# A change to a kernel

A Trainium2 kernel in Tile. Each change is traced through the code before it is run; then its result is given, and at the end why.

## The inputs

From the reference program:

~~~python
D_MODEL = 1024
BATCH = 1
SEQ = 128
DEPTH = 1
DEC_BATCH = 1
DEC_SEQ = 1024
PAST_LEN = 256
GRID_W = 64
MIX_W = D_MODEL
FOURIER_W = MIX_W // 2
FOURIER_HEADS = 4
FOURIER_HD = FOURIER_W // FOURIER_HEADS
GLA_DV_W = MIX_W - FOURIER_W
GLA_DK_W = GLA_DV_W // 2
GLA_HEADS = 4
DV = GLA_DV_W // GLA_HEADS
DK = GLA_DK_W // GLA_HEADS
GATE_RANK = 16
GATE_TEMP = 16.0
CHUNK = 64
D_FF = 11 * D_MODEL // 4
EPS = 1e-6
POS_BASE = 10000.0
S_F = FOURIER_W
S_Q = S_F + GLA_DK_W
S_K = S_Q + GLA_DK_W
S_V = S_K + GLA_DV_W
S_AF = S_V + GATE_RANK
S_AB = S_AF + GATE_RANK
IN_COLS = S_AB + GLA_DV_W
kernel_name = "hymba_fnet_gla_convffn_diffusion_step"
_first_inputs = setup_inputs
_narrow_inputs = setup_inputs
~~~

The reference program's inputs, by name, type and shape:

~~~text
x_prompt: float32 [1, 128, 1024]
x_sample: float32 [1, 1024, 1024]
state_gla: float32 [1, 1, 2, 4, 64, 128]
c: float32 [1, 1024]
c_ctx: float32 [1024]
g_pre_mix: float32 [1, 1024]
g_post_mix: float32 [1, 1024]
g_pre_ffn: float32 [1, 1024]
g_post_ffn: float32 [1, 1024]
w_ada: float32 [1, 1024, 6144]
b_ada: float32 [1, 6144]
w_in: float32 [1, 1024, 2080]
w_gate_f: float32 [1, 16, 256]
b_gate_f: float32 [1, 256]
w_gate_b: float32 [1, 16, 256]
b_gate_b: float32 [1, 256]
g_gla: float32 [1, 128]
w_out: float32 [1, 1024, 1024]
w_up: float32 [1, 1024, 5632]
conv_w: float32 [1, 3, 5632]
conv_b: float32 [1, 5632]
w_down: float32 [1, 2816, 1024]
~~~

## The kernel

This version passes the check below. Parts that the changes do not touch are left out, as marked.

~~~python
import math
from collections import deque
from contextlib import ExitStack
import numpy as np
import concourse.bass as bass
import concourse.mybir as mybir
import concourse.tile as tile
F32 = mybir.dt.float32
F32R = mybir.dt.float32r
BF16 = mybir.dt.bfloat16
I32 = mybir.dt.int32
AF = mybir.ActivationFunctionType
ALU = mybir.AluOpType
PSUM = bass.MemoryType.PSUM
DRAM = bass.MemoryType.DRAM
P = 128
D = 1024
KT = D // P
NT = 9
NG = 3
GT = 3
GN = GT * P
HEADS = 4
DFF = 2816
NK = DFF // P
EPS = 1e-6
IN_COLS = 2080
C_F, C_Q, C_K, C_V, C_A, C_G = 0, 512, 768, 1024, 1536, 1568
NV = C_G - C_V
ROWS_A = 68
WR, WB, HB, DB, UB = 6, 5, 10, 3, 3
ZSHARE, ASHARE = 4, 2
_ = None
ORDER = [3, _, _, 0, _, _, _, _, 0, 1, 1, _, 2, 2, 0, 0, 1, 1, 2, 2, 0, 0, 1, 1, 2, 2]
ORDER_END = 14
CW_ROWS = 88
YK, GK = 3, 5
XI, LI, FN = 7, 4, 8
class Background:
    def __init__(self):
        self.queue = deque()
    def add(self, gen):
        self.queue.append(gen)
    def tick(self, n=1):
        while n > 0 and self.queue:
            try:
                next(self.queue[0])
                n -= 1
            except StopIteration:
                self.queue.popleft()
    def drain(self):
        while self.queue:
            self.tick()
def steps(nk, ni, tail=2):
    tail = min(tail, nk)
    for k in range(nk - tail):
        for i in range(ni):
            yield k, i
    for i in range(ni):
        for k in range(nk - tail, nk):
            yield k, i
class K:
    def __init__(self, tc, io, outs):
        self.tc = tc
        self.nc = tc.nc
        self.io = io
        self.outs = outs
        self.st = tc.nc.scalar
        self.nw = 0
        self.bg = Background()
        self.slow = Background()
    def hi(self, out, src, eng="a"):
        nc = self.nc
        if eng == "a":
            nc.scalar.copy(out, src)
        elif eng == "p":
            nc.gpsimd.tensor_scalar(out, src, 1.0, 0.0, op0=ALU.mult, op1=ALU.add)
        else:
            nc.vector.tensor_copy(out, src)
    def lo(self, out, src, hi, eng="v"):
        e = self.nc.vector if eng == "v" else self.nc.gpsimd
        e.tensor_tensor(out=out, in0=src, in1=hi.bitcast(F32), op=ALU.subtract)
    def wsplit(self, wh, wl, w, share):
        self.nw += 1
        self.split(wh, wl, w, el="p" if self.nw % share == 0 else "v")
    def split(self, out_hi, out_lo, src, eh="a", el="v"):
        self.hi(out_hi, src, eh)
        self.lo(out_lo, src, out_hi, el)
    def mm3(self, out, ah, al, bh, bl, first, last):
        mm = self.nc.tensor.matmul
        mm(out, ah, bh, start=first, stop=False)
        mm(out, ah, bl, start=False, stop=False)
        mm(out, al, bh, start=False, stop=last)
    def rstd(self, pool, ss, n, scale):
        nc = self.nc
        r = pool.tile([P, n], F32, tag="rstd", name="rstd", bufs=4)
        nc.vector.tensor_scalar(r, ss, scale, EPS, op0=ALU.mult, op1=ALU.add)
        nc.gpsimd.tensor_tensor(out=r, in0=r, in1=self.neghalf[:, :n], op=ALU.pow)
        return r
    def run(self):
        tc, nc, io = self.tc, self.nc, self.io
        pool = lambda es, name, **kw: es.enter_context(tc.tile_pool(name=name, reuse_waits="tile", **{"bufs": 1, **kw}))
        with ExitStack() as es:
# ... lines 104 to 106 left out
            dram = lambda n, w: [self.dr.tile([P, w], F32, name=f"{n}{t}") for t in range(NT)]
            self.d_x1 = dram("dx1_", D)
            self.d_gz, self.d_o, self.d_q = (dram(n, 512) for n in ("dgz", "do", "dq"))
            self.d_zf = self.dr.tile([P, NT, 512], F32, name="dzf")
            self.d_g = self.dr.tile([4, D], F32, name="dgates")
            self.constants()
            self.d_y = self.dr.tile([P, HEADS, NT * P], F32, name="dy")
            emid = ExitStack()
            self.mid = pool(emid, "mid", side="right")
            epm = ExitStack()
            self.pm = pool(epm, "psm", bufs=4, space=PSUM)
            egb, ega, edc = ExitStack(), ExitStack(), ExitStack()
            self.gb = pool(egb, "glab")
            self.ga = pool(ega, "glaa")
            def swap():
                ega.close()
                self.dc = pool(edc, "dftc")
            self.swap = swap
            with ExitStack() as e1:
                self.zw = pool(e1, "zw", side="right")
                self.pz = pool(e1, "psz", bufs=4, space=PSUM)
                self.ada_setup()
                self.gla_setup()
                first = self.ada_first()
                next(first)
                self.slow.add(self.ada_rest())
                self.zmm(0, first)
                for g in range(1, NG):
                    self.zmm(g)
                self.slow.drain()
            self.bg.drain()
            with ExitStack() as e2:
                self.dp = pool(e2, "dft", side="right")
                self.pd = pool(e2, "psd", bufs=4, space=PSUM)
                self.pu, self.utag = self.pm, "m"
                self.Sb = self.S
                for t in (8, 7, 6):
                    self.bg.add(self.final(t, self.gb))
                self.dft()
                self.bg.drain()
            edc.close()
            egb.close()
# ... lines 149 to 157 left out
            for g in (2, 1, 0):
                if g:
                    for t in (3 * g - 1, 3 * g - 2, 3 * g - 3):
                        self.bg.add(self.final(t, self.ob))
                else:
                    self.bg.add(self.norm2(2))
                self.out_mm(g)
            eoa.close()
# ... lines 166 to 174 left out
    def constants(self):
        nc, c, io = self.nc, self.c, self.io
        self.rc = c.tile([16, P], F32, name="rc")
        self.ra = c.tile([49, P], F32, name="ra")
        rows = lambda a: a.rearrange("o (r p) -> (o r) p", p=P)
        ba = rows(io["b_ada"])
        nc.sync.dma_start(self.rc[0:8, :], io["c_ctx"].rearrange("(r p) -> r p", p=P))
        nc.scalar.dma_start(self.rc[8:16, :], rows(io["c"]))
        self.ident = c.tile([P, P], F32, name="ident")
        nc.sync.dma_start(self.ident, io["k_ident"])
        self.late = [(self.ra[0:16, :], ba[0:16]), (self.ra[16:32, :], ba[24:40]),
                     (self.ra[32:40, :], rows(io["g_pre_mix"])), (self.ra[40:48, :], rows(io["g_pre_ffn"])),
                     (self.ra[48:49, :], io["g_gla"])]
        self.neghalf = c.tile([P, 4], F32, name="neghalf")
        nc.gpsimd.memset(self.neghalf, -0.5)
        self.cw = c.tile([P, 4, 44], F32, name="cw")
        self.cols = c.tile([P, 49], F32, name="cols")
        self.AB = c.tile([P, 2, 2, 2, KT], F32, name="AB")
    def gla_setup(self):
        nc, io, ga, gb, mid = self.nc, self.io, self.ga, self.gb, self.mid
        self.d0 = ga.tile([P, HEADS, P + 1], F32, name="d0")
        nc.vector.memset(self.d0, 1.0)
        nc.vector.memset(self.d0[:, :, 0:1], 0.0)
        self.maskf = gb.tile([P, P], I32, name="maskf")
        self.dbl = gb.tile([P, P], F32, name="dbl")
        self.sgn = ga.tile([P, 2], F32, name="sgn")
        nc.gpsimd.memset(self.sgn[0:64, 0:1], 1.0 / 16)
        nc.gpsimd.memset(self.sgn[0:64, 1:2], -1.0 / 16)
        nc.gpsimd.memset(self.sgn[64:128, 0:1], -1.0 / 16)
        nc.gpsimd.memset(self.sgn[64:128, 1:2], 1.0 / 16)
        self.ones = ga.tile([P, 1], F32, name="ones")
        nc.gpsimd.memset(self.ones, 1.0)
        self.zh = ga.tile([P, GN], F32R, name="zh")
        self.zl = ga.tile([P, GN], F32R, name="zl")
        nc.gpsimd.memset(self.zh.bitcast(F32)[0:64], 0.0)
        nc.gpsimd.memset(self.zh.bitcast(F32)[0:1], 1.0)
        nc.gpsimd.memset(self.zl.bitcast(F32)[0:64], 0.0)
        self.sk = [mid.tile([P, HEADS, P], F32, name=f"sk{t}") for t in range(1, NT)]
        self.sk.insert(0, None)
        self.fac = [mid.tile([P, 3, HEADS], F32, name=f"fac{t}") for t in range(NT)]
        self.S = mid.tile([P, HEADS, P], F32, name="S")
        self.wg = ga.tile([P, HEADS, P], F32, tag="E", name="wg")
        nc.gpsimd.memset(self.wg, 0.0)
    def gla_loads(self):
        nc, io, ga, wg = self.nc, self.io, self.ga, self.wg
        for o, s in ((0, "f"), (1, "b")):
            hs = slice(64 * o, 64 * o + 64)
            for base in (64, 96):
                nc.sync.dma_start(wg[base + 16 * o:base + 16 + 16 * o, :, hs],
                                  io["w_gate_" + s].rearrange("o r (h d) -> (o r) h d", d=64))
            nc.sync.dma_start(wg[0:1, :, hs], io["b_gate_" + s].rearrange("o (h d) -> o h d", d=64))
        self.wgh = ga.tile([P, HEADS, P], F32R, name="wgh")
        self.wgl = ga.tile([P, HEADS, P], F32R, name="wgl")
        self.split(self.wgh, self.wgl, wg)
        nc.sync.dma_start(self.maskf, io["k_mask"])
        nc.sync.dma_start(self.dbl, io["k_dbl"])
        nc.sync.dma_start(self.S, io["k_state"])
    def wtile(self, n=512, first=False):
        zw = self.zw
        if first:
            tag = ("kt", "qh", "ql", "kh", "kl", "ah", "al", "wr")[self.nw % 8]
            w = (zw if tag == "wr" else self.gb).tile([P, n], F32, tag=tag, name="wr", bufs=WR if tag == "wr" else 2)
        else:
            w = zw.tile([P, n], F32, tag="wr", name="wr", bufs=WR)
        wh = zw.tile([P, n + 32 if n > 512 else n], F32R, tag="wh", name="wh", bufs=WB)
        wl = zw.tile([P, 512], F32R, tag="wl", name="wl", bufs=WB)
        return w, wh, wl
    def ada_setup(self):
        nc, c, io, zw = self.nc, self.c, self.io, self.zw
        self.load_pc(zw)
        ps = self.pm.tile([P, 512], F32, tag="m", name="ps_c")
        nc.tensor.transpose(ps[:, :16], self.rc, self.ident[:16, :16])
        sc = zw.tile([P, 2, KT], F32, name="sc")
        nc.scalar.activation(sc, ps[:, :16].rearrange("p (s k) -> p s k", s=2), AF.Silu)
        self.sil = st = zw.tile([P, 4 * KT + P], F32R, name="st")
        nc.gpsimd.memset(st.bitcast(F32), 0.0)
        for s in range(2):
            nc.scalar.copy(st[:, s:4 * KT:4], sc[:, s, :])
        for s in range(2):
            nc.vector.tensor_tensor(out=st[:, 2 + s:4 * KT:4], in0=sc[:, s, :],
                                    in1=st[:, s:4 * KT:4].bitcast(F32), op=ALU.subtract)
        self.sel = zw.tile([4, 2], F32, name="sel")
        nc.scalar.dma_start(self.sel, io["k_sel"])
    def ada_half(self, col, res):
        nc, zw = self.nc, self.zw
        first = col < 2 * D
        early = col % D == 0 and first
        acc = (self.pz if early else self.pm).tile([P, 512], F32, tag="z" if early else "m", name="ada")
        for k in range(KT):
            w, wh, wl = self.wtile(first=first)
            nc.sync.dma_start(w, self.io["w_ada"][0, k * P:(k + 1) * P, col:col + 512])
            self.wsplit(wh, wl, w, 1 << 30 if first else ASHARE)
            nc.tensor.matmul(acc, self.sil[:, 4 * k:4 * k + P], wh, start=k == 0, stop=False)
            nc.tensor.matmul(acc, self.sil[:, 4 * k:4 * k + P], wl, start=False, stop=k == KT - 1)
            if k < KT - 1:
                yield
        r = zw.tile([4, 512], F32, tag="adar", name="adar", bufs=1)
        nc.scalar.copy(r, acc[0:4, :])
        res.append(r)
    def modulate(self, which, base, n, bcol, gcol):
        nc = self.nc
        ks = slice(4 * n, 4 * n + 4)
        for what in (1, 0):
            res = []
            yield from self.ada_half(base + what * D + n * 512, res)
            pp = self.pm.tile([P, 512], F32, tag="m", name="ps_col")
            for k in range(4):
                nc.tensor.matmul(pp[:, 2 * k:2 * k + 2], res[0][:, k * P:k * P + P], self.sel, start=True, stop=True)
            pc = pp[:, :8].rearrange("p (k s) -> p s k", s=2)
            for s in range(2):
                o = self.AB[:, which, 1 - what, s, ks]
                b = bcol + 8 * what + 4 * n
                nc.vector.tensor_tensor(out=o, in0=pc[:, s, :], in1=self.cols[:, b:b + 4], op=ALU.add)
                if what:
                    nc.vector.scalar_tensor_tensor(o, o, 1.0, self.cols[:, gcol + 4 * n:gcol + 4 * n + 4],
                                                   op0=ALU.add, op1=ALU.mult)
            yield
    def gate(self, i, p):
        nc, io, zw = self.nc, self.io, self.zw
        for n in range(2):
# ... lines 295 to 297 left out
            gq, gb = (zw.tile([2, 512], F32, tag=n, name=n, bufs=1) for n in ("gq", "gb"))
            nc.sync.dma_start(gq, io["g_post_ffn" if i else "g_post_mix"][:, o:o + 512].to_broadcast([2, 512]))
            nc.sync.dma_start(gb, io["b_ada"][:, p * D + o:p * D + o + 512].to_broadcast([2, 512]))
            pp = self.pm.tile([P, 512], F32, tag="m", name="ps_g")
# ... lines 302 to 306 left out
    def ada_first(self):
        nc = self.nc
        for n in range(2):
            for i, _ in enumerate(self.modulate(0, 0, n, 0, 32)):
# ... lines 311 to 313 left out
                if n == 0 and i == LI:
                    for dst, src in self.late:
                        nc.sync.dma_start(dst, src)
                    ps = self.pm.tile([P, 512], F32, tag="m", name="ps_c")
# ... lines 318 to 324 left out
    def ada_rest(self):
        nc, io = self.nc, self.io
        cwr = io["conv_w"].rearrange("o j (k p) -> (o j k) p", p=P)
        cr = [self.zw.tile([CW_ROWS, P], F32, tag="stg", name=f"cr{i}", bufs=2) for i in range(2)]
# ... lines 329 to 331 left out
        for i in range(2):
            ps = self.pm.tile([P, 512], F32, tag="m", name="ps_cw")
# ... lines 334 to 340 left out
    def load_gates(self, i, pool):
        nc = self.nc
        self.G = []
        for s in range(2):
            g = pool.tile([P, D], F32, name=f"G{s}")
            nc.sync.dma_start(g, self.d_g[2 * i + s:2 * i + s + 1, :].to_broadcast([P, D]))
            self.G.append(g)
    def normalise(self, x):
        nc = self.nc
        junk = self.hx.tile([P, D], BF16, tag="junk", name="junk", bufs=1)
        ss = self.hx.tile([P, 1], F32, tag="ss", name="ss", bufs=4)
        nc.scalar.activation(junk, x, AF.Square, accum_out=ss)
        return self.rstd(self.hx, ss, 1, 1.0 / D)
    def to_h(self, xs, g, which, pool, tag, k, hp):
        nc = self.nc
        pp = pool.tile([P, 512], F32, tag=tag, name="ps_x")
# ... lines 357 to 359 left out
        hk = hp.tile([P, GN], F32R, tag="hh", name="hh", bufs=nb)
        lk = hp.tile([P, GN], F32R, tag="hl", name="hl", bufs=nb)
        raw = self.hx.tile([P, GN], F32, tag="hraw", name="hraw", bufs=2)
        A = self.AB[:, which, 0]
        B = self.AB[:, which, 1]
# ... lines 365 to 367 left out
        self.split(hk, lk, raw, eh="p")
        return hk, lk
    def load_pc(self, pool):
        self.pc = pool.tile([P, 512], F32, name="pc")
        self.nc.sync.dma_start(self.pc, self.io["k_pc"])
    def xtile(self, t, pool, x):
        nc, io = self.nc, self.io
# ... lines 375 to 379 left out
        if t < 3 and pool is self.zw:
            pr = self.gb.tile([P, 512], F32, tag=("at", "kv")[i], name="pr", bufs=1)
        else:
            pr = pool.tile([P, 512], F32, tag="pr", name="pr", bufs=1)
# ... lines 384 to 388 left out
    def xload(self, g):
        nc = self.nc
        self.xs = xs = []
        for t in range(3 * g, 3 * g + 3):
            x = self.hx.tile([P, D], F32, tag="x", name="x", bufs=3)
            self.xtile(t, self.zw, x)
            r = self.normalise(x)
            nc.vector.tensor_scalar(x, x, r, None, op0=ALU.mult)
            xs.append(x)
    def xprep(self, g):
        self.hnext = []
        for k in range(KT):
            self.hnext.append(self.to_h(self.xs, g, 0, self.pm, "m", k, self.hx))
            yield
    def zmm(self, g, first=None):
        nc, io, zw, ga, gb = self.nc, self.io, self.zw, self.ga, self.gb
        w_in = io["w_in"][0]
        self.h = h = self.hnext
        def weights(col, n):
            cache = {}
            def get(k):
                if k not in cache:
                    w, wh, wl = self.wtile(n)
                    nc.sync.dma_start(w, w_in[k * P:(k + 1) * P, col:col + n])
                    if n > 512:
                        self.hi(wh[:, :n], w)
                        self.lo(wl, w[:, :512], wh[:, :512])
                        self.lo(wh[:, n:], w[:, 512:], wh[:, 512:n])
                    else:
                        self.wsplit(wh, wl, w, ZSHARE)
                    cache[k] = (wh, wl)
                    return cache[k], True
                return cache[k], False
            return get
        def tick(new):
            if new:
                self.bg.tick()
                self.slow.tick()
        acc = [self.pz.tile([P, 512], F32, tag="z", name="zv") for _ in range(4)]
        get = weights(C_V, NV)
        v = [None] * 3
        for k, i in steps(KT, 4):
# ... lines 431 to 452 left out
            else:
                vh = gb.tile([P, 512], F32R, tag="vh", name="vh", bufs=3)
                vl = gb.tile([P, 512], F32R, tag="vl", name="vl", bufs=3)
# ... lines 456 to 460 left out
        def run(order):
            for i in order:
                if callable(i):
                    i()
                elif i is not None:
                    next(gl[i])
                yield
# ... lines 468 to 472 left out
        acc = [self.pz.tile([P, GN], F32, tag="z", name="zqk") for _ in range(4)]
        get = weights(C_Q, 512)
        for k, i in steps(KT, 4):
# ... lines 476 to 479 left out
            if k == KT - 1:
                if i == 0:
                    qk += [ga.tile([P, HEADS, GN], F32, tag=f"qk{j}", name=f"qk{j}") for j in range(2)]
# ... lines 483 to 493 left out
        for name, col in (("f", C_F), ("g", C_G)):
# ... lines 495 to 497 left out
            acc = [self.pz.tile([P, 512], F32, tag="z", name="zt") for _ in range(3)]
            get = weights(col, 512)
            for k, i in steps(KT, 3):
# ... lines 501 to 509 left out
                if name == "g":
                    st = zw.tile([P, 512], F32, tag="stg", name="stg", bufs=2)
                    nc.scalar.activation(st, acc[i], AF.Silu)
                    self.st.dma_start(self.d_gz[t], st)
                else:
                    st = zw.tile([P, 512], F32, tag="stg", name="stf", bufs=2)
                    nc.scalar.copy(st, acc[i])
                    self.st.dma_start(self.d_zf[:, t, :], st)
    def decays(self):
        nc = self.nc
        self.u = u = self.ga.tile([P, 3, HEADS, P + 1], F32, tag="u", name="u")
        nc.gpsimd.memset(u[:, :, :, 0:1], 0.0)
        la = u[:, :, :, 1:]
        tiles = lambda a: a.rearrange("p (i t) -> p i t", i=3)
        y = self.ga.tile([P, 3, HEADS, P], F32, tag="qk1", name="y")
        for h in range(HEADS):
            py = self.pm.tile([P, GN], F32, tag="m", name="ps_y")
            self.mm3(py, self.wgh[:, h, :], self.wgl[:, h, :], self.zh, self.zl, True, True)
            nc.scalar.activation(la[:, :, h, :], tiles(py), AF.Abs)
            nc.vector.tensor_scalar(y[:, :, h, :], tiles(py), 0.0, None, op0=ALU.min)
        nc.scalar.activation(la, la, AF.Exp, scale=-1.0)
        nc.scalar.activation(la, la, AF.Ln, bias=self.ones)
        nc.vector.tensor_tensor(out=la, in0=y, in1=la, op=ALU.subtract)
        yield
    def gla(self, t, dec, qk, v):
        nc = self.nc
        i = t % 3
        ts = slice(i * P, (i + 1) * P)
        H3 = [P, HEADS, P]
        def tmp(tag, dt=F32, bufs=2):
            gp = self.ga if tag in ("E", "ep") else self.gb
            return gp.tile(H3, dt, tag=tag, name=tag, bufs=bufs)
        def bc(col, rows=slice(0, P)):
            n = rows.stop - rows.start
            return col[rows, :, None].to_broadcast([n, HEADS, P])
        fl = lambda a: a.rearrange("p h d -> p (h d)")
        cs = self.ga.tile([P, HEADS, P + 1], F32, tag="cs", name="cs", bufs=1)
        nc.vector.tensor_tensor_scan(cs.rearrange("p h t -> p (h t)"), self.d0.rearrange("p h t -> p (h t)"),
                                     self.u[:, i].rearrange("p h t -> p (h t)"), 0.0, op0=ALU.mult, op1=ALU.add)
        f, b = slice(0, 64), slice(64, 128)
        Rf, Rb, T = cs[:, :, 64], cs[:, :, 63], cs[:, :, P]
        E = tmp("E", bufs=1)
        nc.vector.tensor_tensor(out=E[f], in0=cs[f, :, 1:], in1=bc(Rf, f), op=ALU.subtract)
        nc.vector.tensor_tensor(out=E[b], in0=cs[b, :, 0:P], in1=bc(Rb, b), op=ALU.subtract)
        ep = tmp("ep", bufs=1)
        nc.scalar.activation(ep, E, AF.Exp, scale=self.sgn[:, 0:1])
        nc.scalar.activation(E, E, AF.Exp, scale=self.sgn[:, 1:2])
        fac = self.fac[t]
        nc.vector.tensor_copy(fac[f, 0, :], Rf[f])
        nc.vector.tensor_copy(fac[b, 1, :], Rb[b])
        nc.vector.tensor_tensor(out=fac[f, 1, :], in0=T[f], in1=Rf[f], op=ALU.subtract)
        nc.vector.tensor_tensor(out=fac[b, 0, :], in0=T[b], in1=Rb[b], op=ALU.subtract)
        nc.vector.tensor_copy(fac[:, 2, :], T)
        nc.scalar.activation(fac, fac, AF.Exp, scale=1.0 / 16)
        yield
        q = ep
        nc.gpsimd.tensor_tensor(out=q, in0=qk[0][:, :, ts], in1=ep, op=ALU.mult)
        kt = tmp("kt")
        nc.vector.tensor_tensor(out=kt, in0=qk[1][:, :, ts], in1=E, op=ALU.mult)
        qh, ql, kh, kl = (tmp(n, F32R) for n in ("qh", "ql", "kh", "kl"))
        self.split(qh, ql, q)
        self.split(kh, kl, kt)
        if t > 0:
            self.st.dma_start(self.d_q[t], fl(q))
        yield
        pf = self.pm.tile(H3, F32, tag="m", name="ps_f")
        pb = self.pm.tile(H3, F32, tag="m", name="ps_b")
        for h in range(HEADS):
            for pp, r in ((pf, f), (pb, b)):
                self.mm3(pp[:, h, :], kh[r, h, :], kl[r, h, :], qh[r, h, :], ql[r, h, :], True, True)
        at = tmp("at", bufs=1)
        nc.scalar.copy(at, pb)
        nc.vector.copy_predicated(at, self.maskf[:, None, :].to_broadcast(H3), pf)
        nc.gpsimd.tensor_tensor(out=at, in0=at, in1=self.dbl[:, None, :].to_broadcast(H3), op=ALU.mult)
        ah, al = tmp("ah", F32R), tmp("al", F32R)
        self.split(ah, al, at)
        yield
        pk = self.pm.tile(H3, F32, tag="m", name="ps_k")
        for h in range(HEADS):
            nc.tensor.transpose(pk[:, h, :], kt[:, h, :], self.ident)
        kth, ktl = tmp("kth", F32R, 1), tmp("ktl", F32R, 1)
        self.split(kth, ktl, pk)
        yield
        vh, vl = v[i]
        po = self.pm.tile(H3, F32, tag="m", name="ps_o")
        for h in range(HEADS):
            s = slice(h * P, (h + 1) * P)
            self.mm3(po[:, h, :], ah[:, h, :], al[:, h, :], vh[:, s], vl[:, s], True, True)
        if t < NT - 3:
            o, kv = tmp("at", bufs=1), tmp("kv", bufs=1)
        else:
            x = self.hx.tile([P, D], F32, tag="x", name="ox", bufs=3).rearrange("p (j h d) -> p j h d", j=2, h=HEADS)
            o, kv = x[:, 0], x[:, 1]
        nc.scalar.copy(o, po)
        self.st.dma_start(self.d_o[t], fl(o))
        yield
        pv = self.pm.tile(H3, F32, tag="m", name="ps_v")
        for h in range(HEADS):
            s = slice(h * P, (h + 1) * P)
            self.mm3(pv[:, h, :], kth[:, h, :], ktl[:, h, :], vh[:, s], vl[:, s], True, True)
        nc.vector.tensor_tensor(out=kv, in0=pv, in1=bc(fac[:, 1, :]), op=ALU.mult)
        if t == 0:
            self.st.dma_start(self.outs[2], kv)
        else:
            sk, S = self.sk[t], self.S
            nc.scalar.copy(sk[b], kv[b])
            nc.gpsimd.tensor_tensor(out=sk[f], in0=S[f], in1=bc(fac[:, 0, :], f), op=ALU.mult)
            if t < NT - 1:
                nc.gpsimd.tensor_tensor(out=S[f], in0=S[f], in1=bc(fac[:, 2, :], f), op=ALU.mult)
                nc.gpsimd.tensor_tensor(out=S[f], in0=S[f], in1=kv[f], op=ALU.add)
        yield
    def backward(self, t):
        nc = self.nc
        b = slice(64, 128)
        bc = lambda col: col[b, :, None].to_broadcast([64, HEADS, P])
        sk, fac, S = self.sk[t], self.fac[t], self.Sb
        if t > 1:
            self.Sb = n = self.mid.tile([P, HEADS, P], F32, tag="Sb", name="Sb", bufs=2)
            nc.gpsimd.tensor_tensor(out=n[b], in0=S[b], in1=bc(fac[:, 2, :]), op=ALU.mult)
            nc.gpsimd.tensor_tensor(out=n[b], in0=n[b], in1=sk[b], op=ALU.add)
        nc.gpsimd.tensor_tensor(out=sk[b], in0=S[b], in1=bc(fac[:, 0, :]), op=ALU.mult)
    def dft_constants(self):
        nc, io, dc = self.nc, self.io, self.dc
        def const(src, shape, name):
            raw = self.zw.tile(shape, F32, tag="wr", name=name + "r", bufs=WR)
            nc.sync.dma_start(raw, src)
            h = dc.tile(shape, F32R, name=name + "h")
            l = dc.tile(shape, F32R, name=name + "l")
            self.split(h, l, raw)
            return h, l
        self.ce, self.co = [], []
        self.csp = const(io["k_csp"], [P, P], "csp")
        yield
        self.cd = const(io["k_cd"], [P, 2, P], "cd")
        yield
        for lst, src, n, m in ((self.ce, "k_cse", "ce", 2), (self.co, "k_cso", "co", 4)):
            for t in range(m):
                lst.append(const(io[src][t], [P, 512], f"{n}{t}"))
                yield
    def dft(self):
        nc, io, dp = self.nc, self.io, self.dp
        H3 = [P, HEADS, P]
        def psum(shape):
            return self.pd.tile(shape, F32, tag="d", name="ps_d")
        csp, cd, ce, co = self.csp, self.cd, self.ce, self.co
        def tmp(tag, dt=F32R, bufs=2):
            return dp.tile(H3, dt, tag=tag, name=tag, bufs=bufs)
        def load(h):
            z = dp.tile([P, 8, P], F32, tag="zs", name="zs", bufs=2)
            nc.sync.dma_start(z, self.d_zf[:, 1:, h * P:(h + 1) * P])
            return z
        z = tmp("e", F32)
        eh, el = tmp("eh"), tmp("el")
        zs = [load(0), load(1)]
        nc.sync.dma_start(z.rearrange("p h d -> p (h d)"), self.d_zf[:, 0, :])
        zh, zl = eh, el
        self.split(zh, zl, z)
        pa = psum(H3)
        for h in range(HEADS):
            self.mm3(pa[:, h, :], zh[:, h, :], zl[:, h, :], csp[0], csp[1], True, True)
        abh, abl = tmp("abh"), tmp("abl")
        self.split(abh, abl, pa)
        pp, pq = psum([P, HEADS, 66]), psum([P, HEADS, 64])
        self.mm3(pp, cd[0][:, 0, :], cd[1][:, 0, :], abh[:, :, 0:66], abl[:, :, 0:66], True, True)
        self.mm3(pq, cd[0][:, 1, :], cd[1][:, 1, :], abh[:, :, 64:128], abl[:, :, 64:128], True, True)
        qs = dp.tile([P, HEADS, 64], F32, tag="qs", name="qsp", bufs=2)
        nc.scalar.copy(qs, pq)
        yp = dp.tile(H3, F32, tag="ys", name="yp", bufs=2)
        nc.vector.tensor_copy(yp[:, :, 0:65:64], pp[:, :, 0:65:64])
        nc.vector.tensor_tensor(out=yp[:, :, 1:64], in0=pp[:, :, 1:64], in1=qs[:, :, 1:64], op=ALU.subtract)
        nc.vector.tensor_tensor(out=yp[:, :, 127:64:-1], in0=pp[:, :, 1:64], in1=qs[:, :, 1:64], op=ALU.add)
        self.st.dma_start(self.d_y[:, :, 0:P], yp)
        pend = None
        def second(h, odd, ah, al, y):
            half = slice(256, 512)
            ps = psum([P, 512])
            self.mm3(ps[:, :256], cd[0][:, 0, :], cd[1][:, 0, :], ah[:, :256], al[:, :256], True, True)
            self.mm3(ps[:, half], cd[0][:, 1, :], cd[1][:, 1, :], ah[:, half], al[:, half], True, True)
            pp = ps[:, :256]
            if not odd:
                ny = psum([P, 2])
                self.mm3(ny, cd[0][:, 0, :], cd[1][:, 0, :], ah[:, 256:258], al[:, 256:258], True, True)
            qs = dp.tile([P, 256], F32, tag="qs", name="qs", bufs=2)
            nc.scalar.copy(qs, ps[:, half])
            if odd:
                nc.vector.tensor_tensor(out=y[:, 1:512:2], in0=pp[:, 0:256], in1=qs, op=ALU.subtract)
                nc.vector.tensor_tensor(out=y[:, 1023:512:-2], in0=pp[:, 0:256], in1=qs, op=ALU.add)
                self.st.dma_start(self.d_y[:, h, P:], y)
            else:
                nc.vector.tensor_copy(y[:, 0:1], pp[:, 0:1])
                nc.vector.tensor_copy(y[:, 512:513], ny[:, 0:1])
                nc.vector.tensor_tensor(out=y[:, 2:512:2], in0=pp[:, 1:256], in1=qs[:, 1:256], op=ALU.subtract)
                nc.vector.tensor_tensor(out=y[:, 1022:512:-2], in0=pp[:, 1:256], in1=qs[:, 1:256], op=ALU.add)
        for h in range(HEADS):
            z = zs[h]
            if h in (1, 2):
                zs.append(load(h + 1))
            y = dp.tile([P, 1024], F32, tag="ys", name="ys", bufs=2)
            for odd in range(2):
                m = co if odd else ce
                e = tmp("e", F32)
                (nc.vector if odd else nc.gpsimd).tensor_tensor(out=e, in0=z[:, 0:4, :], in1=z[:, 4:8, :],
                                        op=ALU.subtract if odd else ALU.add)
                if not odd:
                    f = tmp("ee", F32, 1)
                    for p, op in enumerate((ALU.add, ALU.subtract)):
                        nc.vector.tensor_tensor(out=f[:, 2 * p:2 * p + 2], in0=e[:, 0:2], in1=e[:, 2:4], op=op)
                    e = f
                eh, el = tmp("eh"), tmp("el")
                self.split(eh, el, e)
                pa = psum([P, 512])
                ah = dp.tile([P, 512], F32R, tag="abh", name="abh", bufs=2)
                al = dp.tile([P, 512], F32R, tag="abl", name="abl", bufs=2)
                if odd:
                    for t in range(4):
                        self.mm3(pa, eh[:, t, :], el[:, t, :], *m[t], t == 0, t == 3)
                    self.split(ah, al, pa)
                else:
                    for p in range(2):
                        for t in range(2):
                            self.mm3(pa[:, p * 256:p * 256 + 256], eh[:, 2 * p + t, :], el[:, 2 * p + t, :],
                                     *(a[:, t * 256:t * 256 + 256] for a in m[p]), t == 0, t == 1)
                    pick = lambda a: a.rearrange("p (c two) -> p two c", two=2)
                    self.split(pick(ah), pick(al), pa.rearrange("p (two c) -> p two c", two=2))
                if pend is not None:
                    second(*pend)
                if h > 0:
                    self.bg.tick(2)
                pend = (h, odd, ah, al, y)
        second(*pend)
    def final(self, t, op):
        nc = self.nc
        H3 = [P, HEADS, P]
        fl = lambda a: a.rearrange("p h d -> p (h d)")
        names = {} if op is not self.gb else dict(
            gz="kh", fo="kl", fq="at", sh="ah", sl="al", fqh="kth", fql="ktl", sq="kv")
        def tmp(tag, dt=F32, bufs=2):
            tag = names.get(tag, tag)
            if names:
                bufs = 1 if tag in ("at", "kth", "ktl", "kv") else 2
            return op.tile(H3, dt, tag=tag, name=tag, bufs=bufs)
        i = t % 3
        if i == 2:
            self.mxn = [[self.hx.tile([P, GN], F32R, tag=n, name=n, bufs=HB) for _ in range(HEADS)]
                        for n in ("hh", "hl")]
        mx = self.mxn
        gz, o = tmp("gz"), tmp("fo")
        nc.sync.dma_start(fl(gz), self.d_gz[t])
        nc.sync.dma_start(fl(o), self.d_o[t])
        if t > 0:
            self.backward(t)
            q = tmp("fq")
            nc.sync.dma_start(fl(q), self.d_q[t])
            sh, sl, qh, ql = (tmp(n, F32R, 1) for n in ("sh", "sl", "fqh", "fql"))
            self.split(sh, sl, self.sk[t])
            self.split(qh, ql, q)
            yield
            ps = self.pu.tile(H3, F32, tag=self.utag, name="ps_i")
            for h in range(HEADS):
                self.mm3(ps[:, h, :], qh[:, h, :], ql[:, h, :], sh[:, h, :], sl[:, h, :], True, True)
            nc.vector.tensor_tensor(out=o, in0=ps, in1=o, op=ALU.add)
        sq = tmp("sq", BF16, 1)
        ss = self.hx.tile([P, HEADS], F32, tag="ss4", name="ss4", bufs=3)
        for h in range(HEADS):
            nc.scalar.activation(sq[:, h, :], o[:, h, :], AF.Square, accum_out=ss[:, h:h + 1])
        r = self.rstd(self.hx, ss, HEADS, 1.0 / P)
        for h in range(HEADS):
            nc.vector.scalar_tensor_tensor(gz[:, h, :], o[:, h, :], r[:, h:h + 1], gz[:, h, :],
                                           op0=ALU.mult, op1=ALU.mult)
        yield
        pt = self.pu.tile(H3, F32, tag=self.utag, name="ps_t")
        for h in range(HEADS):
            nc.tensor.transpose(pt[:, h, :], gz[:, h, :], self.ident)
        s = slice(i * P, (i + 1) * P)
        for h in range(HEADS):
            gain = self.cols[:, 48:49]
            nc.scalar.activation(mx[0][h][:, s], pt[:, h, :], AF.Copy, scale=gain)
            nc.vector.scalar_tensor_tensor(mx[1][h][:, s], pt[:, h, :], gain, mx[0][h][:, s].bitcast(F32),
                                           op0=ALU.mult, op1=ALU.subtract)
        yield
    def wide(self, src, cache, k):
        nc, wd = self.nc, self.wd
        new = k not in cache
        if new:
            w = wd.tile([P, D], F32, tag="dr", name="dr", bufs=2)
            nc.sync.dma_start(w, src[k * P:(k + 1) * P, :])
            wh = wd.tile([P, D], F32R, tag="dh", name="dh", bufs=DB)
            wl = wd.tile([P, D], F32R, tag="dl", name="dl", bufs=DB)
            self.split(wh, wl, w)
            cache[k] = (wh, wl)
        return cache[k], new
    def out_mm(self, g):
        nc, io, op = self.nc, self.io, self.oa
        mx = self.mxn
        acc = [self.pa.tile([P, 2, 512], F32, tag="acc", name="acc") for _ in range(3)]
        yh, yl = (op.tile([P, HEADS, GN], F32R, tag=f"y{j}", name=f"y{j}", bufs=1) for j in range(2))
        order = [4, 5, 6, 7, 0, 1, 2, 3]
        for k, i in steps(KT, 3):
            kk = order[k]
            if kk not in self.wout:
                w = self.wo.tile([P, D], F32, tag="or", name="or", bufs=2)
                nc.sync.dma_start(w, io["w_out"][0, kk * P:(kk + 1) * P, :])
                self.wout[kk] = [self.wo.tile([P, D], F32R, name=f"o{n}{kk}") for n in "hl"]
                self.split(*self.wout[kk], w)
            wh, wl = self.wout[kk]
            if k == YK and i == 0:
                for h in range(HEADS):
                    yr = op.tile([P, GN], F32, tag="yr", name="yr", bufs=2)
                    nc.sync.dma_start(yr, self.d_y[:, h, g * GN:(g + 1) * GN])
                    self.split(yh[:, h, :], yl[:, h, :], yr)
            if k == GK and i == 0 and g == NG - 1:
                self.load_gates(0, op)
# ... lines 822 to 832 left out
            if k == KT - 1:
                t = 3 * g + i
                hx = g == 2 or g == 1 and i == 0
                x = (self.hx if hx else op).tile([P, D], F32, tag="x", name="xr", bufs=3 if hx else 2)
# ... lines 837 to 839 left out
    def post(self, pool, acc, x, G, dst, add="p", st=None):
        st = st or self.st
        nc = self.nc
        fa = acc.rearrange("p n c -> p (n c)")
        r = self.normalise(fa)
        y = pool.tile([P, D], F32, tag="yo", name="yo", bufs=1)
        nc.vector.scalar_tensor_tensor(y, fa, r, G, op0=ALU.mult, op1=ALU.mult)
        (nc.gpsimd if add == "p" else nc.vector).tensor_tensor(out=x, in0=y, in1=x, op=ALU.add)
        st.dma_start(dst, x)
    def norm2(self, g):
        nc = self.nc
        xs = []
        for t in range(3 * g, 3 * g + 3):
            x = self.hx.tile([P, D], F32, tag="x", name="x", bufs=3)
# ... lines 854 to 863 left out
    def ffn(self, g):
        nc, io, fp = self.nc, self.io, self.fp
        w_up, w_down = io["w_up"][0], io["w_down"][0]
        h = self.hnext
        acc = [self.pa.tile([P, 2, 512], F32, tag="acc", name="acc") for _ in range(3)]
        def up(kk, raws, j):
            res = []
            for half in range(2):
                idx = half * NK + kk
                wh = self.fu.tile([P, KT, P], F32R, tag="uh", name="uh", bufs=UB)
                wl = self.fu.tile([P, KT, P], F32R, tag="ul", name="ul", bufs=UB)
                self.split(wh, wl, raws[half][:, :, j * P:(j + 1) * P], eh="a" if half else "p")
                pu = self.pu.tile([P, GN], F32, tag="u", name="ps_u")
                for k in range(KT):
                    self.mm3(pu, wh[:, k, :], wl[:, k, :], *h[k], k == 0, k == KT - 1)
                t1 = fp.tile([P, GN], F32, tag=f"t{half}", name=f"t{half}", bufs=2)
# ... lines 880 to 894 left out
            a = fp.tile([P, GN], F32, tag="a", name="a", bufs=2)
            nc.vector.tensor_tensor(out=a, in0=val, in1=gate, op=ALU.mult)
            ah = fp.tile([P, GN], F32R, tag="ah", name="ah", bufs=4)
            al = fp.tile([P, GN], F32R, tag="al", name="al", bufs=4)
# ... lines 899 to 902 left out
        def down(kk, i):
            (wh, wl), _ = self.wide(w_down, cache, kk)
            ah, al = acts[kk]
            s = slice(i * P, (i + 1) * P)
            for n in range(2):
                ns = slice(n * 512, n * 512 + 512)
                self.mm3(acc[i][:, n, :], ah[:, s], al[:, s], wh[:, ns], wl[:, ns], kk == 0, kk == NK - 1)
        for kk in range(NK):
            j = kk % 2
            if j == 0:
                raws = []
                for half in range(2):
                    raw = self.fr.tile([P, KT, 2 * P], F32, tag=f"ur{half}", name=f"ur{half}", bufs=2)
# ... lines 916 to 929 left out
        for i in range(3):
            t = 3 * g + i
            x = fp.tile([P, D], F32, tag="x1", name="x1", bufs=3)
# ... lines 933 to 944 left out
    pr, pc = emb(16), emb(64)
# ... lines 946 to 973 left out
def kernel(**inputs):
# ... lines 975 to 977 left out
    arrays, io = {}, {}
    def give(name, a):
        a = np.ascontiguousarray(a)
        arrays[f"in_{name}_dram"] = a
        io[name] = nc.dram_tensor(f"in_{name}_dram", a.shape, mybir.dt.from_np(a.dtype), kind="ExternalInput").ap()
# ... lines 983 to 991 left out
    outs = [nc.dram_tensor(f"out_{i}_dram", s, F32, kind="ExternalOutput").ap() for i, s in enumerate(shapes)]
# ... lines 993 to 995 left out
    yp, ys, st = (np.asarray(r.results[0][f"out_{i}_dram"]) for i in range(3))
    st = st.reshape(2, 64, HEADS, P).transpose(0, 2, 1, 3).reshape(1, 1, 2, HEADS, 64, P)
    return yp.reshape(1, P, D), ys.reshape(1, 1024, D), np.ascontiguousarray(st)
~~~

## The check

Each version is built for the chip and then run in the instruction-level simulator with its race detector on. The run must end, and the outputs must be finite and agree with the reference within bounds. A version can fail by a data race, a semaphore race, a deadlock, NaN or inf, wrong values, a read of memory that it has not written, or a refusal by the build. The simulator fills memory that was never written with NaN and refuses most reads of bytes that still belong to an earlier tile. Tile gives a tile its slot at its first write; tiles of one tag take their slots in the order in which the code first writes them, while other ready work may be reordered; a deadlock over slots is found when the kernel is built.

## Change 1, to the kernel above

~~~diff
--- before.py
+++ after.py
@@ -31,8 +31,8 @@
 WR, WB, HB, DB, UB = 6, 5, 10, 3, 3
 ZSHARE, ASHARE = 4, 2
 _ = None
-ORDER = [3, _, _, 0, _, _, _, _, 0, 1, 1, _, 2, 2, 0, 0, 1, 1, 2, 2, 0, 0, 1, 1, 2, 2]
-ORDER_END = 14
+ORDER = [3, _, _, 0, _, _, _, _, 0, 0, 1, 1, 1, 0, 2, 2, 2, 0, 0, 1, 1, 1, 2, 2, 2]
+ORDER_END = 16
 CW_ROWS = 88
 YK, GK = 3, 5
 XI, LI, FN = 7, 4, 8
@@ -139,7 +139,6 @@
                 self.dp = pool(e2, "dft", side="right")
                 self.pd = pool(e2, "psd", bufs=4, space=PSUM)
                 self.pu, self.utag = self.pm, "m"
-                self.Sb = self.S
                 for t in (8, 7, 6):
                     self.bg.add(self.final(t, self.gb))
                 self.dft()
@@ -197,6 +196,9 @@
         nc.vector.memset(self.d0[:, :, 0:1], 0.0)
         self.maskf = gb.tile([P, P], I32, name="maskf")
         self.dbl = gb.tile([P, P], F32, name="dbl")
+        self.qd = [gb.tile([P, HEADS, 2, P], F32R, name=f"q{n}") for n in "hl"]
+        for q in self.qd:
+            nc.gpsimd.memset(q.bitcast(F32), 0.0)
         self.sgn = ga.tile([P, 2], F32, name="sgn")
         nc.gpsimd.memset(self.sgn[0:64, 0:1], 1.0 / 16)
         nc.gpsimd.memset(self.sgn[0:64, 1:2], -1.0 / 16)
@@ -212,7 +214,6 @@
         self.sk = [mid.tile([P, HEADS, P], F32, name=f"sk{t}") for t in range(1, NT)]
         self.sk.insert(0, None)
         self.fac = [mid.tile([P, 3, HEADS], F32, name=f"fac{t}") for t in range(NT)]
-        self.S = mid.tile([P, HEADS, P], F32, name="S")
         self.wg = ga.tile([P, HEADS, P], F32, tag="E", name="wg")
         nc.gpsimd.memset(self.wg, 0.0)
     def gla_loads(self):
@@ -228,12 +229,14 @@
         self.split(self.wgh, self.wgl, wg)
         nc.sync.dma_start(self.maskf, io["k_mask"])
         nc.sync.dma_start(self.dbl, io["k_dbl"])
-        nc.sync.dma_start(self.S, io["k_state"])
+        nc.sync.dma_start(self.sk[1][0:64], io["k_state"][0:64])
+        nc.sync.dma_start(self.sk[NT - 1][64:128], io["k_state"][64:128])
     def wtile(self, n=512, first=False):
         zw = self.zw
         if first:
-            tag = ("kt", "qh", "ql", "kh", "kl", "ah", "al", "wr")[self.nw % 8]
-            w = (zw if tag == "wr" else self.gb).tile([P, n], F32, tag=tag, name="wr", bufs=WR if tag == "wr" else 2)
+            tag = ("kt", "kh", "vh", "kl", "ah", "vl", "al", "wr")[self.nw % 8]
+            bufs = WR if tag == "wr" else 3 if tag[0] == "v" else 2
+            w = (zw if tag == "wr" else self.gb).tile([P, n], F32, tag=tag, name="wr", bufs=bufs)
         else:
             w = zw.tile([P, n], F32, tag="wr", name="wr", bufs=WR)
         wh = zw.tile([P, n + 32 if n > 512 else n], F32R, tag="wh", name="wh", bufs=WB)
@@ -566,29 +569,24 @@
         nc.gpsimd.tensor_tensor(out=q, in0=qk[0][:, :, ts], in1=ep, op=ALU.mult)
         kt = tmp("kt")
         nc.vector.tensor_tensor(out=kt, in0=qk[1][:, :, ts], in1=E, op=ALU.mult)
-        qh, ql, kh, kl = (tmp(n, F32R) for n in ("qh", "ql", "kh", "kl"))
-        self.split(qh, ql, q)
+        qh, ql = self.qd
+        kh, kl = (tmp(n, F32R) for n in ("kh", "kl"))
+        for d, r in enumerate((f, b)):
+            self.split(qh[r, :, d, :], ql[r, :, d, :], q[r])
         self.split(kh, kl, kt)
         if t > 0:
             self.st.dma_start(self.d_q[t], fl(q))
         yield
-        pf = self.pm.tile(H3, F32, tag="m", name="ps_f")
-        pb = self.pm.tile(H3, F32, tag="m", name="ps_b")
-        for h in range(HEADS):
-            for pp, r in ((pf, f), (pb, b)):
-                self.mm3(pp[:, h, :], kh[r, h, :], kl[r, h, :], qh[r, h, :], ql[r, h, :], True, True)
         at = tmp("at", bufs=1)
-        nc.scalar.copy(at, pb)
-        nc.vector.copy_predicated(at, self.maskf[:, None, :].to_broadcast(H3), pf)
+        for h in range(0, HEADS, 2):
+            ps = self.pm.tile([P, 2, 2, P], F32, tag="m", name="ps_a")
+            for j in range(2):
+                self.mm3(ps[:, j], kh[:, h + j, :], kl[:, h + j, :], qh[:, h + j], ql[:, h + j], True, True)
+            nc.scalar.copy(at[:, h:h + 2, :], ps[:, :, 1, :])
+            nc.vector.copy_predicated(at[:, h:h + 2, :], self.maskf[:, None, :].to_broadcast([P, 2, P]), ps[:, :, 0, :])
         nc.gpsimd.tensor_tensor(out=at, in0=at, in1=self.dbl[:, None, :].to_broadcast(H3), op=ALU.mult)
         ah, al = tmp("ah", F32R), tmp("al", F32R)
         self.split(ah, al, at)
-        yield
-        pk = self.pm.tile(H3, F32, tag="m", name="ps_k")
-        for h in range(HEADS):
-            nc.tensor.transpose(pk[:, h, :], kt[:, h, :], self.ident)
-        kth, ktl = tmp("kth", F32R, 1), tmp("ktl", F32R, 1)
-        self.split(kth, ktl, pk)
         yield
         vh, vl = v[i]
         po = self.pm.tile(H3, F32, tag="m", name="ps_o")
@@ -603,6 +601,12 @@
         nc.scalar.copy(o, po)
         self.st.dma_start(self.d_o[t], fl(o))
         yield
+        pk = self.pm.tile(H3, F32, tag="m", name="ps_k")
+        for h in range(HEADS):
+            nc.tensor.transpose(pk[:, h, :], kt[:, h, :], self.ident)
+        kth, ktl = tmp("kth", F32R, 1), tmp("ktl", F32R, 1)
+        self.split(kth, ktl, pk)
+        yield
         pv = self.pm.tile(H3, F32, tag="m", name="ps_v")
         for h in range(HEADS):
             s = slice(h * P, (h + 1) * P)
@@ -611,23 +615,22 @@
         if t == 0:
             self.st.dma_start(self.outs[2], kv)
         else:
-            sk, S = self.sk[t], self.S
-            nc.scalar.copy(sk[b], kv[b])
-            nc.gpsimd.tensor_tensor(out=sk[f], in0=S[f], in1=bc(fac[:, 0, :], f), op=ALU.mult)
+            sk = self.sk
+            if t > 1:
+                nc.scalar.copy(sk[t - 1][b], kv[b])
             if t < NT - 1:
-                nc.gpsimd.tensor_tensor(out=S[f], in0=S[f], in1=bc(fac[:, 2, :], f), op=ALU.mult)
-                nc.gpsimd.tensor_tensor(out=S[f], in0=S[f], in1=kv[f], op=ALU.add)
-        yield
-    def backward(self, t):
+                nc.gpsimd.tensor_tensor(out=sk[t + 1][f], in0=sk[t][f], in1=bc(fac[:, 2, :], f), op=ALU.mult)
+                nc.gpsimd.tensor_tensor(out=sk[t + 1][f], in0=sk[t + 1][f], in1=kv[f], op=ALU.add)
+        yield
+    def states(self, t, s):
         nc = self.nc
         b = slice(64, 128)
-        bc = lambda col: col[b, :, None].to_broadcast([64, HEADS, P])
-        sk, fac, S = self.sk[t], self.fac[t], self.Sb
+        bc = lambda col, r: col[r, :, None].to_broadcast([r.stop - r.start, HEADS, P])
+        sk, fac = self.sk, self.fac[t]
         if t > 1:
-            self.Sb = n = self.mid.tile([P, HEADS, P], F32, tag="Sb", name="Sb", bufs=2)
-            nc.gpsimd.tensor_tensor(out=n[b], in0=S[b], in1=bc(fac[:, 2, :]), op=ALU.mult)
-            nc.gpsimd.tensor_tensor(out=n[b], in0=n[b], in1=sk[b], op=ALU.add)
-        nc.gpsimd.tensor_tensor(out=sk[b], in0=S[b], in1=bc(fac[:, 0, :]), op=ALU.mult)
+            nc.gpsimd.tensor_tensor(out=s[b], in0=sk[t][b], in1=bc(fac[:, 2, :], b), op=ALU.mult)
+            nc.gpsimd.tensor_tensor(out=sk[t - 1][b], in0=s[b], in1=sk[t - 1][b], op=ALU.add)
+        nc.gpsimd.tensor_tensor(out=s, in0=sk[t], in1=bc(fac[:, 0, :], slice(0, P)), op=ALU.mult)
     def dft_constants(self):
         nc, io, dc = self.nc, self.io, self.dc
         def const(src, shape, name):
@@ -742,11 +745,11 @@
         H3 = [P, HEADS, P]
         fl = lambda a: a.rearrange("p h d -> p (h d)")
         names = {} if op is not self.gb else dict(
-            gz="kh", fo="kl", fq="at", sh="ah", sl="al", fqh="kth", fql="ktl", sq="kv")
+            gz="kh", fo="kl", fq="at", sh="ah", sl="al", fqh="kth", fql="ktl", sq="kv", st="st")
         def tmp(tag, dt=F32, bufs=2):
             tag = names.get(tag, tag)
             if names:
-                bufs = 1 if tag in ("at", "kth", "ktl", "kv") else 2
+                bufs = 1 if tag in ("at", "kth", "ktl", "kv", "st") else 2
             return op.tile(H3, dt, tag=tag, name=tag, bufs=bufs)
         i = t % 3
         if i == 2:
@@ -757,11 +760,12 @@
         nc.sync.dma_start(fl(gz), self.d_gz[t])
         nc.sync.dma_start(fl(o), self.d_o[t])
         if t > 0:
-            self.backward(t)
+            st = tmp("st", bufs=1)
+            self.states(t, st)
             q = tmp("fq")
             nc.sync.dma_start(fl(q), self.d_q[t])
             sh, sl, qh, ql = (tmp(n, F32R, 1) for n in ("sh", "sl", "fqh", "fql"))
-            self.split(sh, sl, self.sk[t])
+            self.split(sh, sl, st)
             self.split(qh, ql, q)
             yield
             ps = self.pu.tile(H3, F32, tag=self.utag, name="ps_i")
~~~

### Trace

1. The hunks, in order.
- `ORDER`, `ORDER_END`: a new interleave of the `gla` generators 0, 1, 2 and of entry 3.
- `self.Sb = self.S` removed.
- `self.qd`: two persistent `[P, HEADS, 2, P]` F32R tiles in `gb`, zeroed through an F32 bitcast.
- `self.S` removed from `mid`.
- `k_state` goes to `sk[1][0:64]` and `sk[8][64:128]`.
- `wtile(first)`: tags `qh`, `ql` replaced by `vh`, `vl` with 3 bufs.
- `gla`: q split into `qd` by quadrant pair; scores in two `ps_a` tiles of tag `m`; the `kt` transpose moves behind the `po` stage.
- State recurrences rewritten on `sk`; `backward` becomes `states(t, s)`, tag `Sb` gone.
- `final`: new tag `st`, 1 buf, split into `sh`, `sl`.

2. Does `ORDER` advance each generator often enough? `gla` has six yields: S1 scan and `E`/`ep`, S2 q and `kt`, S3 scores and `ah`/`al`, S4 `po` and `o`, S5 transpose and `kth`/`ktl`, S6 `pv` and `kv`. The old list has six each of 0, 1, 2. The new tail `0,0,1,1,1,0,2,2,2,0,0,1,1,1,2,2,2` plus the early 0 gives 0 six times, 1 six times, 2 six times. The list has 25 entries against 26. The use of `ORDER_END` and the tick counts in `zmm` are left out.

3. The resulting code order is 0:S1, 0:S2, 0:S3, 1:S1, 1:S2, 1:S3, 0:S4, 2:S1, 2:S2, 2:S3, 0:S5, 0:S6, 1:S4, 1:S5, 1:S6, 2:S4, 2:S5, 2:S6. A slot frees only when every accessor of the earlier tile is done, and first writes of a tag follow code order. Each tag is walked along this order.

4. `E`, `ep` (1 buf): written in S1, last read in S2 by the `kt` product, the q split and the `d_q` store. 0:S2 precedes 1:S1, and 1:S2 precedes 2:S1. `cs` is read only inside S1. `qd` is one persistent pair: written 0:S2, read 0:S3, rewritten 1:S2, read 1:S3, so each score reads its own tile's q.

5. `kt` (`kt = tmp("kt")`, 2 bufs) now lives from S2 to S5. kt0 takes slot A at 0:S2, kt1 slot B at 1:S2. kt2 at 2:S2 needs slot A, whose last reader is `nc.tensor.transpose(pk[:, h, :], kt[:, h, :], self.ident)` in 0:S5, written later in the code than 2:S2. In the old order the transpose of tile 0 (old 0:S4) also came after 2:S2, so this inversion alone is resolvable: the scheduler may run ready work of tile 0 ahead. The question is whether 0:S5 can now finish without anything that depends on kt2.

6. 0:S5 begins with `pk = self.pm.tile(H3, F32, tag="m", name="ps_k")`. Tag `m` has 4 slots and its tiles are first written in code order. The `m` tiles in order: `ps_a`×2 (0:S3), `ps_a`×2 (1:S3), `ps_o` (0:S4), `ps_a`×2 (2:S3), then `ps_k` (0:S5). So pk0 is first written only after both `ps_a` tiles of tile 2.

7. The first write of tile 2's `ps_a` is `self.mm3(ps[:, j], kh[:, h + j, :], kl[...], ...)`. It reads kh2 and kl2, which come from `self.split(kh, kl, kt)` on kt2. The chain closes: kt2 waits for the release of kt0; kt0 waits for the transposes into pk0; pk0 waits behind `ps_a` of tile 2 in tag order; that matmul waits for kh2, which waits for kt2. Slot B offers no exit: kt1 is read by 1:S5, whose `pk` is later still in `m`. In the passing order `2, 2, 0, 0` put pk0 before tile 2's `pf`/`pb`, which is why it had no cycle. This one depends on no timing.

8. `ah`/`al` (2 bufs): tile 0 written 0:S3, read 0:S4; tile 1 written 1:S3; tile 2 at 2:S3 reuses the slot freed in 0:S4. That tag is sound. `kh`/`kl` are freed in each S3.

9. `at` (1 buf) holds scores and, for `t < NT - 3`, also `o`. Order: at0, at1, o0 (0:S4), at2, o1, o2. at1 is freed by its split into ah1, which has a free slot; o0 is freed by the `d_o` store; at2 by its split into ah2. But `o, kv = tmp("at"), tmp("kv")`: kv0 is first written in 0:S6, kv1 in 1:S6, each read inside its stage. `kth`/`ktl` run S5 then S6 per tile without interleave. No second cycle appears here.

10. The new score matmul. `ps` is 2×2×128 fp32 = 2048 bytes, one bank; `ps[:, j]` is 256 columns. Contraction is over 128 partitions; column block d=0 of `qd` is nonzero only on 0:64 and d=1 only on 64:128, the other halves zero from the memset and never rewritten. Each `mm3` group completes before the next `start=True`, which clears bits and leaves data, per the Trainium skill, "PSUM — Partial Sum Buffer". Block 1 goes to the copy and block 0 to the predicated overwrite, matching old `pb` and `pf`. The q split operands all start at the same partition, 0 or 64.

11. The states. Forward: `sk[1][f]` holds the initial state, `sk[t+1][f] = sk[t][f]*fac2 + kv[f]` for t=1..7, with S6 in ascending t. Backward: `sk[t-1][b] = kv_t[b]` for t=2..8, `sk[8][b]` from the DMA. `states(8)` sets `sk[7][b] = sk[8][b]*fac2 + kv_8`, down to `states(2)`; `states(1)` skips that. Then `s = sk[t]*fac0` on all partitions. Every half is written before it is read, and the values equal the old ones. `final` runs 8, 7, 6, then 5..0, descending.

12. `wtile`: `vh`/`vl` use 3 bufs as in `zmm`; the tiles are 2 KiB like the others, released by their split. Space in `gb`: minus `qh`, `ql` 8 KiB, plus `qd` 8 KiB, plus `st` 2 KiB; `mid` loses `S` and `Sb`, 6 KiB; `ob` gains 2 KiB. The total cannot be formed from the printed lines.

13. Weighing. Arithmetic, banks and state handling hold. The cycle of steps 5 to 7 among tags `kt`, `kh` and `m` stands on every schedule, in the first group already, provided entry i maps to tile 3g+i, as the six-per-index count indicates. Slot deadlocks are found at build, before any simulation. The expected result is a deadlock reported by the build.

Verdict before the run: it deadlocks (chance of passing: 7 in 100).

### Result

The version deadlocked.

~~~text
DeadlockException: Deadlock detected!
Tile x_2772 (needed by I-2773, InstDMACopy from kernel.py::382) is waiting for a slot of tag 'x' (without tag= or offset=, a tile's tag is its name) of pool 'hx' (bufs=3); all of that tag's slots are held by x_1452, x_1466, x_1480.
Tile pr_2788 (needed by I-2789, InstDMACopy from kernel.py::388) is waiting for a slot of tag 'pr' (without tag= or offset=, a tile's tag is its name) of pool 'zw' (bufs=1); all of that tag's slots are held by pr_2774.
Tile u_3464 (needed by I-3465, InstMemset from kernel.py::524) is waiting for a slot of tag 'u' (without tag= or offset=, a tile's tag is its name) of pool 'glaa' (bufs=1); all of that tag's slots are held by u_2164.
Tile gq_3365 (needed by I-3367, InstDMACopy from kernel.py::302) is waiting for a slot of tag 'gq' (without tag= or offset=, a tile's tag is its name) of pool 'zw' (bufs=1); all of that tag's slots are held by gq_3044.
Tile gb_3366 (needed by I-3368, InstDMACopy from kernel.py::303) is waiting for a slot of tag 'gb' (without tag= or offset=, a tile's tag is its name) of pool 'zw' (bufs=1); all of that tag's slots are held by gb_3045.
Tile kt_1412 (needed by I-1413, InstTensorTensor from kernel.py::571) is waiting for a slot of tag 'kt' (without tag= or offset=, a tile's tag is its name) of pool 'glab' (bufs=2); all of that tag's slots are held by kt_1129, kt_1247.
Tile wh_1946 (needed by I-1949, InstTensorCopy from kernel.py::75) is waiting for a slot of tag 'wh' (without tag= or offset=, a tile's tag is its name) of pool 'zw' (bufs=5); all of that tag's slots are held by wh_1774, wh_1824, wh_1850, wh_1903, wh_1929.
Tile wr_2023 (needed by I-2026, InstDMACopy from kernel.py::415) is waiting for a slot of tag 'wr' (without tag= or offset=, a tile's tag is its name) of pool 'zw' (bufs=6); all of that tag's slots are held by wr_1945, wr_1954, wr_1971, wr_1980, wr_1997, wr_2006.
[cut]
~~~

## Trying a fix

Steps 5 to 7 found it: kt_1412 waits while kt_1129 and kt_1247 hold both `kt` slots, the other printed waits likely following; the message is cut. Tile 0's transpose must precede tile 2's scores in tag `m`. Exchanging two `ORDER` entries supplies that without another `kt` slot's space.

~~~diff
--- before.py
+++ after.py
@@ -32,5 +32,5 @@
 ZSHARE, ASHARE = 4, 2
 _ = None
-ORDER = [3, _, _, 0, _, _, _, _, 0, 0, 1, 1, 1, 0, 2, 2, 2, 0, 0, 1, 1, 1, 2, 2, 2]
+ORDER = [3, _, _, 0, _, _, _, _, 0, 0, 1, 1, 1, 0, 2, 2, 0, 2, 0, 1, 1, 1, 2, 2, 2]
 ORDER_END = 16
 CW_ROWS = 88
~~~

The `ps_k` of tile 0 now comes before tile 2's `ps_a` in tag `m`; its predecessors need only tiles 0 and 1, so kt_1129 can be released. Each generator still advances six times, the list keeps 25 entries, and the split at 16 still follows tile 2's second stage. No pool grows. What remains is the left-out use of the order, and a later fault, such as space for `st` or the mixed partition starts in `states`. Chance of passing: 77 in 100.

The patched version passed the check.

The passing run confirms that the exchange in `ORDER` removes the slot cycle and that the two later faults which the forecast named, space for `st` and the partition starts in `states`, stop nothing in this check; the patched version was not run on a chip. The patch cures the fault. It gives up only the place of tile 2's third stage, which now follows tile 0's fifth. A third `kt` slot would be another place to mend, at the cost of space; no run tried it.

## Why change 1 failed

The deciding rule is the check's: tiles of one tag are first written in code order, so a freeing reader cannot run ahead when its own output tile stands, in a shared tag, behind a tile whose first write depends on the tile that waits for the slot. In the original kernel `2, 2, 0, 0` kept this from arising: tile 0's `ps_k` came before tile 2's `ps_f` and `ps_b` in tag `m`.

On a chip. The build stops while the instructions are being ordered, so no program exists and nothing reaches a chip.

The trace in hindsight. The deciding steps, 5 to 7, hold. Steps 2 and 13 rested on left-out lines of `zmm` (how `ORDER` entries map to tiles, the use of `ORDER_END`); the result fits the mapping assumed. The patched version, differing only in `ORDER`, settles the space doubt of step 12 and bears out steps 10 and 11 in the simulator.

To carry over. When a change moves a tile's last reader among the stages of interleaved generators, or changes the order in which they advance, expand the order by hand. For each tile that needs a reused slot, check whether the freeing reader, or anything that it waits for, writes a tile of a shared tag that comes, in code order, after one that depends on the waiting tile.
